# A change to a kernel

A Trainium2 kernel in raw Bass. Each change is traced through the code before it is run; then its result is given, and at the end why.

## The inputs

From the reference program:

~~~python
D_MODEL = 1024
BATCH = 1
SEQ = 256
DEPTH = 1
CHUNK = 64
MIX_WIDTH = D_MODEL
ATT_WIDTH = D_MODEL // 2
HD = 64
N_Q = ATT_WIDTH // HD
N_KV = 2
GROUP = N_Q // N_KV
ML_WIDTH = MIX_WIDTH - ATT_WIDTH
ML_H = 4
ML_D = ML_WIDTH // ML_H
CONV_W = 4
ROPE_THETA = 10000.0
ATT_Q_W = N_Q * HD
ATT_KV_W = N_KV * HD
IN_SIZES = (ATT_Q_W, ATT_KV_W, ATT_KV_W, ML_WIDTH, ML_WIDTH, ML_WIDTH, ML_WIDTH, ML_H, ML_H)
IN_WIDTH = ATT_Q_W + 2 * ATT_KV_W + 4 * ML_WIDTH + 2 * ML_H
N_MEM = 256
MEM_HEADS = 4
MEM_HD = D_MODEL // MEM_HEADS
N_EXPERTS = 32
TOP_K = 4
D_FF = D_MODEL
SWIGLU_LIMIT = 7.0
SWIGLU_ALPHA = 1.702
MOE_BLOCK = 256
DEEPNORM_ALPHA = (2.0 * DEPTH) ** 0.25
DEEPNORM_BETA = (8.0 * DEPTH) ** -0.25
LN_EPS = 1e-5
kernel_name = 'hybrid_swa_mlstm_moe_encoder_layer'
_drawn_inputs = setup_inputs
def setup_inputs(seed: int = 0) -> dict:
    key = jax.random.key(seed)
    ks = iter(jax.random.split(key, 32))
    nrm = lambda shape: jax.random.normal(next(ks), shape, jnp.float32)
    L = DEPTH
    beta = DEEPNORM_BETA
    col_scale = np.concatenate([
        np.ones(ATT_Q_W + ATT_KV_W), np.full(ATT_KV_W, beta),
        np.ones(2 * ML_WIDTH), np.full(ML_WIDTH, beta), np.ones(ML_WIDTH + 2 * ML_H)]).astype(np.float32)
    return {
        'x': nrm((BATCH, SEQ, D_MODEL)),
        'mem': nrm((BATCH, N_MEM, D_MODEL)),
        'w_in': nrm((L, D_MODEL, IN_WIDTH)) * (D_MODEL ** -0.5) * jnp.asarray(col_scale),
        'conv_w': nrm((L, CONV_W, 2 * ML_WIDTH)) * (CONV_W ** -0.5),
        'conv_b': 0.02 * nrm((L, 2 * ML_WIDTH)),
        'attn_sinks': 0.5 * nrm((L, N_Q)),
        'b_igate': 0.1 * nrm((L, ML_H)),
        'b_fgate': jnp.linspace(3.0, 6.0, ML_H)[None, :] + 0.1 * nrm((L, ML_H)),
        'mlstm_norm_w': 1.0 + 0.02 * nrm((L, ML_WIDTH)),
        'w_out': nrm((L, MIX_WIDTH, D_MODEL)) * (MIX_WIDTH ** -0.5) * beta,
        'ln1_g': 1.0 + 0.02 * nrm((L, D_MODEL)),
        'ln1_b': 0.02 * nrm((L, D_MODEL)),
        'w_cq': nrm((L, D_MODEL, D_MODEL)) * (D_MODEL ** -0.5),
        'w_ck': nrm((L, D_MODEL, D_MODEL)) * (D_MODEL ** -0.5),
        'w_cv': nrm((L, D_MODEL, D_MODEL)) * (D_MODEL ** -0.5) * beta,
        'w_co': nrm((L, D_MODEL, D_MODEL)) * (D_MODEL ** -0.5) * beta,
        'ln2_g': 1.0 + 0.02 * nrm((L, D_MODEL)),
        'ln2_b': 0.02 * nrm((L, D_MODEL)),
        'w_router': nrm((L, D_MODEL, N_EXPERTS)) * (D_MODEL ** -0.5),
        'b_router': 0.01 * nrm((L, N_EXPERTS)),
        'w_gu': nrm((L, N_EXPERTS, D_MODEL, 2 * D_FF)) * (D_MODEL ** -0.5) * beta,
        'b_gu': 0.02 * nrm((L, N_EXPERTS, 2 * D_FF)),
        'w_down': nrm((L, N_EXPERTS, D_FF, D_MODEL)) * (D_FF ** -0.5) * beta,
        'b_down': 0.02 * nrm((L, N_EXPERTS, D_MODEL)),
        'ln3_g': 1.0 + 0.02 * nrm((L, D_MODEL)),
        'ln3_b': 0.02 * nrm((L, D_MODEL)),
    }
def setup_inputs(seed=0):
    import zlib
    import numpy as np
    out = dict(_drawn_inputs(seed))
    spreads = {}
    factors = {'conv_b': 8.0,
     'attn_sinks': 56.068,
     'b_igate': 64.0,
     'mlstm_norm_w': 23.522,
     'b_router': 7.414,
     'b_gu': 8.0,
     'b_down': 6.277,
     'ln3_g': 8.03,
     'ln3_b': 7.986}
    for name, (base, spread) in spreads.items():
        noise = np.random.default_rng([zlib.crc32(name.encode()), seed]).standard_normal(out[name].shape)
        drawn = base * np.exp(spread * noise) if base else spread * noise
        out[name] = __import__('jax').numpy.asarray(drawn.astype(out[name].dtype))
    for name, factor in factors.items():
        out[name] = (out[name] * factor).astype(out[name].dtype)
    return out
~~~

## The kernel

This version passes the check below. Parts that the changes do not touch are left out, as marked.

~~~python
from contextlib import ExitStack
import concourse.bass as bass
from concourse import mybir
F32 = mybir.dt.float32
BF16 = mybir.dt.bfloat16
I32 = mybir.dt.int32
U32 = mybir.dt.uint32
ALU = mybir.AluOpType
ACT = mybir.ActivationFunctionType
AX_X = mybir.AxisListType.X
P = 128
D = 1024
SEQ = 256
TT = SEQ // P
# ... lines 15 to 27 left out
N_EXP = 32
TOP_K = 4
# ... lines 30 to 41 left out
SLOTS = 32
GROUPS = P // SLOTS
Q = D // GROUPS
MAX_PASSES = N_EXP + (SEQ * TOP_K) // (SLOTS + 1) + 2
EXP_CHUNKS = 6
UNROLL = 2
LOOPS = N_EXP // UNROLL
SLOT = 4096
RING = 12
FRONT_SLOTS = 6
PIECES = ["akav", "mq", "mk", "mo", "mv", "aq", "ck0", "ck1", "cv1", "wo0", "wo1", "cv0", "cq0", "cq1", "co0", "co1"]
# ... lines 53 to 55 left out
HEAVY_AT = RANK_AT.index(UNROLL)
UNITS_PER_EXPERT = EXP_CHUNKS // 2
# ... lines 58 to 68 left out
def layer_program(nc, x, memT, x_kv, w_mq, w_in, conv_p, early, early_par, late, w_out, ln_p, ln2_cols, w_cq, w_ck, w_cv, w_co,
                  w_router, b_router, w_gu, b_gu, w_down, b_down, out):
    with ExitStack() as ctx:
# ... lines 72 to 83 left out
        wk = sb("wk", [P, 3424])
        psum = [ctx.enter_context(nc.psum_tensor(f"bank{i}", [P, 512], F32)) for i in range(8)]
        def slot_words(i):
            return ring[:, i * SLOT:(i + 1) * SLOT]
        half = SLOT // 2
        S6, S7, S8, S9, S10, S11 = (slot_words(i) for i in range(6, 12))
        memV = S8[:, 0:half].rearrange("p (t n) -> p t n", t=2)
        ebuf = S8[:, half:SLOT]
        memK = S9[:, 0:half].rearrange("p (k t) -> p k t", k=KT)
        memT_sb = S9[:, half:SLOT].rearrange("p (k t) -> p k t", k=KT)
        qbuf = S10[:, 0:half]
        early_c = S10[:, half:half + E_W]
        head = ring[:, RING * SLOT - KT * HEAD_W:].rearrange("p (k n) -> p k n", k=KT)
        xk, kv_w = head[:, :, 0:SEQ], head[:, :, SEQ:HEAD_W]
        tT = S11[:, 0:half].rearrange("p (k t) -> p k t", k=KT)
# ... lines 99 to 104 stand in the diff
        cqT = qbuf.rearrange("p (m t) -> p m t", m=8)
        decay = ebuf[:, 0:1536].rearrange("p (b h t) -> p b h t", b=3, h=ML_H)
        av = ebuf[:, 1536:2048].rearrange("p (c d) -> p c d", c=4)
        cPT = ebuf.rearrange("p (m h t) -> p m h t", m=2, h=MEM_H)
        cP = S10[:, half:SLOT].rearrange("p (h t m) -> p h t m", h=MEM_H, t=TT)
        sigq = S6[:, 0:2048].rearrange("p (m t) -> p m t", m=8)
        prob = S6[:, 0:2048].rearrange("p (t h k) -> p t h k", t=TT, h=N_Q)
        probT = S6[:, 2048:4096].rearrange("p (t h q) -> p t h q", t=TT, h=N_Q)
        row_parts = S6[0:ROWS, 2048:2560].bitcast(BF16).rearrange("p (t h s) -> p t h s", t=TT, h=ML_H)
        value_parts = S6[:, 2560:2572].bitcast(BF16)
        rest = S6[:, 2576:2592].rearrange("p (i c) -> p i c", i=2)
        ident_b, ones_b = S6[:, 2592:2656].bitcast(BF16), S6[:, 2656:2720].bitcast(BF16)
# ... lines 117 to 134 left out
        bdown3 = route_c[:, 0:4 * P].bitcast(BF16)
# ... lines 136 to 179 left out
        xg = wk[:, 0:256].rearrange("p (b g s) -> p b g s", b=2, g=GROUPS)
        xg_second = sm[:, 0:256].rearrange("p (b g s) -> p b g s", b=2, g=GROUPS)
        xrows = wk[:, 256:256 + Q]
# ... lines 183 to 190 left out
        actT = wk[:, 1920:1920 + 2 * P].rearrange("p (b g s) -> p b g s", b=2, g=GROUPS)
# ... lines 192 to 198 left out
        ysb = wk[:, 2176:2688]
        onehot = wk[:, 2176:2432].rearrange("p (j e) -> p j e", j=8)
        tmp8 = wk[:, 2432:2688].rearrange("p (j e) -> p j e", j=8)
        scatT = wk[:, 2688:2944]
        no_rows = wk[:, 2688:2944].bitcast(BF16)
        own_count, keys, beaten, placed, pos_row, earlier, npass_row, npass_own = (wk[:, 512 + 32 * i:544 + 32 * i] for i in range(8))
# ... lines 205 to 213 left out
        first, last = wk[:, 2960:2961], wk[:, 2961:2962]
# ... lines 215 to 246 left out
        lst = sm[:, 220:244].rearrange("p (t c s) -> p t c s", t=TT, c=2)
# ... lines 248 to 256 left out
        unit_landed = [sem(f"unit_landed{i}") for i in range(UNROLL * UNITS_PER_EXPERT)]
        slot_landed = {i: sem(f"slot_landed{i}") for i in (*range(FRONT_SLOTS), *range(FRONT_SLOTS, RING, 2))}
# ... lines 259 to 291 left out
        osel_ready, bias_used = sem("osel_ready"), sem("bias_used")
        centred, scaled_rows, lnm_ready = sem("centred"), sem("scaled_rows"), sem("lnm_ready")
        high_ready, high_taken = sem("high_ready"), sem("high_taken")
        bdown_split, bdown_moved = sem("bdown_split"), sem("bdown_moved")
        chunk_used = [sem(f"chunk_used{c}") for c in range(EXP_CHUNKS)]
        hot_ready, hotg_ready, gath_done, xg_ready = sem("hot_ready"), sem("hotg_ready"), sem("gath_done"), sem("xg_ready")
        gcl_ready, sgm_ready, act_ready = sem("gcl_ready"), sem("sgm_ready"), sem("act_ready")
        scT_done, scT_ready, aT_done, aT_ready = sem("scT_done"), sem("scT_ready"), sem("aT_done"), sem("aT_ready")
        y_ready, scattered = sem("y_ready"), sem("scattered")
        xrows_ready, xgT_done = sem("xrows_ready"), sem("xgT_done")
# ... lines 302 to 304 left out
        half_landed, quarter_landed = sem("half_landed"), sem("quarter_landed")
        y_low = sem("y_low")
        weighted, spread_ready, scale_ready, shifted = sem("weighted"), sem("spread_ready"), sem("scale_ready"), sem("shifted")
# ... lines 308 to 316 left out
        def chunk_slot(u, c):
            return UNIT_SLOT[u * UNITS_PER_EXPERT + c // 2] + c % 2
        front_loads = [len(range(s, len(PIECES), FRONT_SLOTS)) - (s == 0) if s < FRONT_SLOTS else 0 for s in range(RING)]
# ... lines 320 to 350 left out
        def _(sp):
# ... lines 352 to 354 left out
            def load_piece(n, piece):
# ... lines 356 to 359 left out
                sp.dma_start(slot_view(s, width), columns(w, c0, width)).then_inc(slot_landed[s], 16)
            for piece in LOAD_ORDER:
                if piece == "mq":
                    mq_words = slot_words(front_slot("mq")[0])
                    sp.dma_start(mq_words[:, 0:half], w_mq[:, 0:half]).then_inc(mq_half, 16)
                    sp.dma_start(mq_words[:, half:SLOT], w_mq[:, half:SLOT]).then_inc(slot_landed[front_slot("mq")[0]], 16)
# ... lines 366 to 370 left out
            def load_piece_of_expert(e, c):
                src = w_gu[e, c // 2] if c < 4 else w_down[e]
                landed = unit_landed[e * UNITS_PER_EXPERT + c // 2] if c % 2 else slot_landed[chunk_slot(e, c)]
                sp.dma_start(slot_words(chunk_slot(e, c)), src[:, (c % 2) * SLOT:(c % 2) * SLOT + SLOT]).then_inc(landed, 16)
            def load_unit(e, u, i):
                at = UNIT_SLOT[u * UNITS_PER_EXPERT + i] * SLOT
                src = w_gu[bass.ds(e, 1), i].rearrange("o p n -> (o p) n") if i < 2 else w_down[bass.ds(e, 1)].rearrange("o p n -> (o p) n")
                sp.dma_start(ring[:, at:at + 2 * SLOT], src).then_inc(unit_landed[u * UNITS_PER_EXPERT + i], 16)
# ... lines 379 to 399 left out
            def load_last_pieces(e, i, used):
                at = UNIT_SLOT[UNITS_PER_EXPERT + i]
                src = w_gu[bass.ds(e, 1), i].rearrange("o p n -> (o p) n") if i < 2 else w_down[bass.ds(e, 1)].rearrange("o p n -> (o p) n")
                sp.wait_ge(chunk_used[2 * i], used)
                sp.nop(nofuse=True)
                sp.dma_start(slot_words(at), src[:, 0:SLOT]).then_inc(slot_landed[at], 16)
                sp.wait_ge(chunk_used[2 * i + 1], used)
                sp.nop(nofuse=True)
                done = unit_landed[UNITS_PER_EXPERT + i]
                if i < 2:
                    sp.dma_start(slot_words(at + 1), src[:, SLOT:2 * SLOT]).then_inc(done, 16)
                else:
                    cuts = (0, half, half + half // 2, SLOT)
                    for lo, hi, landed in zip(cuts, cuts[1:], (half_landed, quarter_landed, done)):
                        sp.dma_start(slot_words(at + 1)[:, lo:hi], src[:, SLOT + lo:SLOT + hi]).then_inc(landed, 16)
            def load_later(e0, ending=False):
                passes_till = [sp.value_load(cum_i[0:1, bass.ds(e0 + (u - UNROLL), 1)], min_val=1, max_val=MAX_PASSES) for u in range(UNROLL)]
                experts = [sp.value_load(eid_i[0:1, bass.ds(e0 + u, 1)], min_val=0, max_val=N_EXP - 1) for u in range(UNROLL)]
                for u in range(UNROLL):
                    for i in range(UNITS_PER_EXPERT):
# ... lines 420 to 422 left out
                        sp.wait_ge(chunk_used[2 * i], passes_till[u])
                        sp.wait_ge(chunk_used[2 * i + 1], passes_till[u])
                        sp.nop(nofuse=True)
                        load_unit(experts[u], u, i)
            def load_in_pieces(e, u, i, used):
                at = UNIT_SLOT[u * UNITS_PER_EXPERT + i]
                src = w_gu[bass.ds(e, 1), i].rearrange("o p n -> (o p) n") if i < 2 else w_down[bass.ds(e, 1)].rearrange("o p n -> (o p) n")
                for h in range(2):
                    sp.wait_ge(chunk_used[2 * i + h], used)
                    sp.nop(nofuse=True)
                    landed = unit_landed[u * UNITS_PER_EXPERT + i] if h else slot_landed[at]
                    sp.dma_start(slot_words(at + h), src[:, h * SLOT:h * SLOT + SLOT]).then_inc(landed, 16)
# ... lines 435 to 448 left out
            sp.wait_ge(chunk_used[0], sp.value_load(cum_i[0:1, N_EXP - UNROLL:N_EXP - UNROLL + 1], min_val=1, max_val=MAX_PASSES))
            sp.dma_start(ln3p, ln_p[2:3].to_broadcast([P, 2 * D])).then_inc(ln_landed[2], 16)
# ... lines 451 to 455 left out
            sp.dma_start(out[P:2 * P, 512:D], res[:, 1, 512:D]).then_inc(stored, 16)
            sp.wait_ge(final_ready, 2)
            sp.dma_start(out[0:P, 512:D], normal_rows[:, 512:D]).then_inc(stored, 16)
            sp.wait_ge(stored, 32 * TT)
        @block.gpsimd
        def _(pool):
            steps_done = [0]
            def link(ins):
                steps_done[0] += 1
                ins.then_inc(pool_step, 1)
                pool.wait_ge(pool_step, steps_done[0])
# ... lines 467 to 477 left out
            low = slice(2 * N_EXP, P)
            link(nc.gpsimd.tensor_copy(bgu3[low, :], bgu_rest[low, :]))
            link(nc.gpsimd.tensor_tensor(bgu_raw[low, :], bgu_rest[low, :], bgu3[low, :], ALU.subtract))
            nc.gpsimd.tensor_copy(bgu3[low, :], bgu_raw[low, :]).then_inc(bgu_split, 1)
# ... lines 482 to 491 left out
            nc.gpsimd.memset(scatT, 0.0).then_inc(scT_ready, 1)
# ... lines 493 to 498 left out
            for i in range(2):
                s, n = front_slot(f"cv{i}")
                pool.wait_ge(slot_landed[s], 16 * n)
# ... lines 502 to 522 left out
            nc.gpsimd.tensor_tensor(low_cols, low_cols, lnp[:, D:D + 512], ALU.add).then_inc(x2_ready, 1)
            pool.wait_ge(tables_ready, 1)
            nc.gpsimd.tensor_copy(bdown3, bdown_parts).then_inc(bdown_moved, 1)
        @block.tensor
        def _(pe):
            mm = nc.tensor.matmul
# ... lines 529 to 535 left out
            def landed(piece):
                s, n = front_slot(piece)
                pe.wait_ge(slot_landed[s], 16 * n)
                return slot_view(s, SOURCE[piece][2])
            def project_T(u, rhs, between=None):
# ... lines 541 to 547 left out
                for m in range(4):
                    if between and m == 3:
                        between()
                    if u == "mq" and m == 2:
                        pe.wait_ge(slot_landed[front_slot(u)[0]], 16)
# ... lines 553 to 564 left out
            for k in range(KT):
# ... lines 566 to 568 left out
                for t in range(TT):
                    ins = mm(b1[:, VG * t:VG * t + VG], xk[:, k, t * P:(t + 1) * P], w[:, k, P:KV_W], start=k == 0 and t == 0, stop=k == KT - 1,
                             skip_group_check=True)
# ... lines 572 to 578 left out
            mm(psum[4][:, 20:24], tri, logf[:, 1, :], start=False, stop=True).then_inc(cum_ready, 1)
            def turn_parts(n):
                pe.wait_ge(parts_ready, n)
                mm(psum[7][0:ROWS, 0:P], value_parts, ident_b, start=True, stop=True).then_inc(turned, 1)
# ... lines 583 to 788 left out
            def add_rows(t, d):
                mm(psum[2 * t + d][:], scaled_ident, res[:, t, d * 512:(d + 1) * 512], start=False, stop=False, skip_group_check=True)
# ... lines 791 to 824 left out
            mm(psum[5][:], rstd_diag, res[:, 1, 512:D], start=False, stop=True).then_inc(high_ready, 1)
# ... lines 826 to 829 left out
            mm(psum[4][:, 32:64], strict, selm[:, 1, :], start=False, stop=True).then_inc(rank_ready, 1)
# ... lines 831 to 833 left out
            pe.wait_ge(scT_ready, 1)
            open_sum(0, 0)
            def strip(bank, g):
                return psum[bank][SLOTS * g:SLOTS * g + SLOTS, :]
            def gather(first=False):
                for t in range(TT):
                    if first and t == 1:
                        pe.wait_ge(x2_ready, 1)
                        pe.wait_ge(high_taken, 1)
                    for g in range(GROUPS):
                        ins = mm(strip(6, g)[:, 0:Q], hot[:, t, :], res[:, t, Q * g:Q * g + Q],
                                 start=t == 0, stop=t == 1, skip_group_check=True)
                ins.then_inc(gath_done, 1)
            def transpose_gathered():
# ... lines 848 to 863 stand in the diff
            sel = osel.to_broadcast([P, SLOTS])
            def half_columns(cols, g):
                return cols.rearrange("p (h n) -> p h n", h=2)[:, :, Q * g:Q * g + Q]
            def hidden(bank, g):
                return strip(bank, g).rearrange("p (h n) -> p h n", h=2)
            def open_hidden(bank):
                for g in range(GROUPS):
                    mm(hidden(bank, g), sel, half_columns(bgu3[:], g), start=True, stop=False, skip_group_check=True)
            def gate_and_up(bank, rows, words, c):
                w = words.rearrange("p (j n) -> p j n", j=2)
                for kk in range(2):
                    for g in range(GROUPS):
                        ins = mm(hidden(bank, g), rows[:, kk, c, :], half_columns(w[:, kk, :], g), start=False, stop=2 * c + kk == KT - 1,
                                 skip_group_check=True)
                return ins
            def transpose_gates(j):
                pe.wait_ge(hotg_ready, j + 1)
                for t in range(TT):
                    ins = nc.tensor.transpose(psum[7][:, t * P:(t + 1) * P], hotg[:, t].rearrange("p f s -> p (f s)"), ident)
                ins.then_inc(scT_done, 1)
            def transpose_act(j):
                pe.wait_ge(act_ready, j + 1)
                for b in range(2):
                    ins = nc.tensor.transpose(psum[4][:, b * P:(b + 1) * P], act.rearrange("p (q b) -> p b q", b=2)[:, b, :], ident)
                ins.then_inc(aT_done, 1)
            def open_rows():
                for d in range(2):
                    ins = mm(strip(7, 2 * d), sel, bdown3[:, 512 * d:512 * d + 512], start=True, stop=False, skip_group_check=True)
                ins.then_inc(bias_used, 1)
# ... lines 893 to 905 stand in the diff
            passes = pe.alloc_register("passes")
            pe.reg_mov(passes, 0)
            pe.wait_ge(order_ready, 1)
            passes_of_first = pe.value_load(npass_i[0:1, 0:1], min_val=1, max_val=SEQ // SLOTS)
# ... lines 910 to 925 stand in the diff
                    return slot_words(s)
                pe.wait_ge(aT_ready, j + 1)
                pe.wait_ge(osel_ready, j + 1)
# ... lines 929 to 936 stand in the diff
                scatter()
                transpose_gates(j)
                transpose_act(j)
                pe.wait_ge(hot_ready, j + 2)
                gather()
                pe.wait_ge(aT_ready, j + 2)
# ... lines 943 to 971 stand in the diff
                    s = chunk_slot(u, c)
                    if c % 2 == 0:
                        pe.wait_ge(slot_landed[s], 16 * (front_loads[s] + loads))
                        pe.wait_ge(unit_landed[u * UNITS_PER_EXPERT + c // 2], it * 16 + 16)
                    return slot_words(s)
                pe.wait_ge(aT_ready, j + 1)
                pe.wait_ge(osel_ready, j + 1)
                pe.wait_ge(xg_ready, j + 1)
                open_hidden(4)
                pe.wait_ge(hot_ready, j + 2)
                gather()
                w = chunk(0)
                gate_and_up(4, xg, w, 0).then_inc(chunk_used[0], 1)
                pe.wait_ge(xrows_ready, j + 2)
                transpose_gathered()
                open_hidden(6)
                pe.wait_ge(xg_ready, j + 2)
                gate_and_up(6, xg_second, w, 0).then_inc(chunk_used[0], 1)
                pe.wait_ge(y_ready, j + 1)
                pe.wait_ge(scT_ready, j + 1)
                scatter()
                transpose_gates(j)
                for c in range(1, 4):
                    w = chunk(c)
                    gate_and_up(4, xg, w, c).then_inc(chunk_used[c], 1)
                    gate_and_up(6, xg_second, w, c).then_inc(chunk_used[c], 1)
                transpose_act(j)
                pe.wait_ge(aT_ready, j + 2)
                pe.wait_ge(scT_ready, j + 2)
                open_rows()
                low, high = chunk(4), chunk(5)
                for g in range(GROUPS):
                    ins = down_both(low, high, g)
                ins.then_inc(chunk_used[5], 1)
                pe.wait_ge(y_ready, j + 2)
# ... lines 1007 to 1009 left out
                pe.wait_ge(hot_ready, j + 3)
                gather()
                pe.wait_ge(aT_ready, j + 3)
                pe.wait_ge(osel_ready, j + 2)
                pe.wait_ge(scT_ready, j + 3)
                open_rows()
                for g in range(GROUPS):
                    if g == 2:
                        pe.wait_ge(xrows_ready, j + 3)
                        transpose_gathered()
                    ins = down_both(low, high, g)
                ins.then_inc(chunk_used[5], 1)
                pe.reg_add(passes, passes, 2)
            def keep_warm(n):
                for _ in range(n):
# ... lines 1025 to 1033 stand in the diff
            with pe.Fori(0, passes_at(slice(1, 2), 2), 2):
                two_passes(0, 1, 1)
            heavy_turn = HEAVY_AT // UNROLL
            with pe.Fori(1, heavy_turn) as it:
                for u in range(UNROLL):
                    all_passes(it, u)
            for u in range(UNROLL):
                if u == HEAVY_AT % UNROLL:
                    with pe.Fori(0, passes_at(slice(HEAVY_AT, HEAVY_AT + 1), 2), 2):
                        two_passes(heavy_turn, u, 2)
                else:
                    all_passes(heavy_turn, u)
# ... lines 1046 to 1060 stand in the diff
                mm(psum[6 + i][:], ident, shifts[:, 512 * i:512 * i + 512], start=True, stop=False)
            keep_warm(5)
            pe.wait_ge(spread_ready, 2)
            for i in range(2):
                pe.wait_ge(weighted, i + 1)
                mm(psum[6 + i][:], rstd_last, res[:, 0, 512 * i:512 * i + 512], start=False, stop=True).then_inc(shifted, 1)
        @block.scalar
        def _(act_e):
            steps_done = [0]
            af = nc.scalar.activation
            def link(ins):
                steps_done[0] += 1
                ins.then_inc(act_step, 1)
                act_e.wait_ge(act_step, steps_done[0])
# ... lines 1075 to 1088 left out
            af(av[CHUNK:P, 2, :], vals[0:CHUNK, 1, :], ACT.Copy).then_inc(taken["akav"], 1)
            wait_taken(act_e, "akav")
            SWAP = [(32 * i, 32 * (i ^ 1)) for i in range(4)]
            for d, o in SWAP:
                af(akrot[d:d + 32, :], akT[o:o + 32, CHUNK:], ACT.Copy).then_inc(krot_ready, 1)
            act_e.wait_ge(slot_landed[front_slot("mq")[0]], 16)
# ... lines 1095 to 1106 left out
            def take_T(u, dst, which=(0, 1)):
                wait_unit(act_e, u)
                for i in which:
                    af(dst[:, 2 * i:2 * i + 2, :], unit_banks(u)[i][:].rearrange("p (m t) -> p m t", m=2), ACT.Copy).then_inc(taken[u], 1)
# ... lines 1111 to 1120 left out
            for d, o in SWAP:
                af(qrot[d:d + 32], aqT[o:o + 32], ACT.Copy).then_inc(qrot_ready, 1)
# ... lines 1123 to 1126 left out
            def copy_values(t, bank):
                af(mv1[:, t, :, 0:P], bank[:].rearrange("p (h d) -> p h d", h=ML_H), ACT.Copy).then_inc(mo_copied, 1)
            act_e.wait_ge(mo_product, 1)
            af(sigo[:, 0, :], psum[2][:], ACT.Copy).then_inc(mo_copied, 1)
# ... lines 1131 to 1155 left out
            def take_products(u, stages):
                wait_unit(act_e, u)
                for stage, bank in zip(stages, unit_banks(u)):
                    af(stage, bank[:], ACT.Copy).then_inc(taken[u], 1)
            take_products("cvA", [values[0][0]])
            for t in range(TT):
                act_e.wait_ge(pT_ready, t + 1)
                for i in range(2):
                    af(probT[:, t, 4 * i:4 * i + 4, :], psum[4 + 2 * t + i][:].rearrange("p (h q) -> p h q", h=4), ACT.Copy).then_inc(pT_read, 1)
# ... lines 1165 to 1169 left out
            def take_transposed(u, t, halves):
                wait_unit(act_e, u)
                for i in halves:
                    af(tT[:, 4 * i:4 * i + 4, t * P:(t + 1) * P], unit_banks(u)[i][:].rearrange("p (k t) -> p k t", k=4), ACT.Copy).then_inc(taken[u], 1)
            act_e.wait_ge(wo_product, 4)
            act_e.dma_start(lnp, ln_p[0:1].to_broadcast([P, 2 * D])).then_inc(ln_landed[0], 16)
# ... lines 1176 to 1183 left out
            def copy_query(t, i, bank):
                af(queries[t][i], bank[:].rearrange("p (m t) -> p m t", m=4), ACT.Copy).then_inc(cq_copied, 1)
# ... lines 1186 to 1200 left out
            for h in range(MEM_H):
                act_e.wait_ge(cpT_ready, h + 1)
                af(cPT[:, :, h, :], psum[4 + h][:].rearrange("p (m t) -> p m t", m=2), ACT.Copy).then_inc(cpT_read, 1)
# ... lines 1204 to 1206 left out
            act_e.dma_start(lnp, ln_p[1:2].to_broadcast([P, 2 * D])).then_inc(ln_landed[1], 16)
# ... lines 1208 to 1210 left out
            af(tT[:, 0:4, P:2 * P], unit_banks("x2T1")[0][:].rearrange("p (k t) -> p k t", k=4), ACT.Copy).then_inc(low_taken, 1)
            rstd(TT, 1)
            wait_unit(act_e, "x2T1")
            af(tT[:, 4:8, P:2 * P], unit_banks("x2T1")[1][:].rearrange("p (k t) -> p k t", k=4), ACT.Copy).then_inc(taken["x2T1"], 1)
            act_e.wait_ge(centred, 1)
            act_e.wait_ge(rstd_ready, 2)
            af(res[:, 1, 0:512], res[:, 1, 0:512], ACT.Copy, scale=lrs[:, 1:2]).then_inc(scaled_rows, 1)
            af(rstd_diag, ident, ACT.Copy, scale=lrs[:, 1:2]).then_inc(spread_ready, 1)
            act_e.wait_ge(high_ready, 1)
            af(res[:, 1, 512:D], psum[5][:], ACT.Copy).then_inc(high_taken, 1)
            act_e.wait_ge(gath_done, 1)
            af(xrows, psum[6][:, 0:Q], ACT.Copy).then_inc(xrows_ready, 1)
            act_e.wait_ge(xgT_done, 1)
            af(wk[:, 0:2 * P], psum[5][:, 0:2 * P], ACT.Copy).then_inc(xg_ready, 1)
# ... lines 1225 to 1229 left out
            def passes_till(place, least):
                return act_e.value_load(cum_i[0:1, place:place + 1], min_val=least, max_val=MAX_PASSES - N_EXP + least)
            def sigmoid(j):
                act_e.wait_ge(gcl_ready, j + 1)
                af(sgm, gcl, ACT.Sigmoid, scale=SWIGLU_ALPHA).then_inc(sgm_ready, 1)
            def gates(j):
                act_e.wait_ge(scT_done, j + 1)
                af(scatT, psum[7][:, 0:SEQ], ACT.Copy).then_inc(scT_ready, 1)
            def gathered(j, columns):
                act_e.wait_ge(gath_done, j + 1)
                af(xrows, psum[6][:, 0:Q], ACT.Copy).then_inc(xrows_ready, 1)
# ... lines 1241 to 1250 stand in the diff
                gathered(j + 1, wk[:, 0:2 * P])
                rows_out(j)
            def two_passes(j):
                gathered(j + 1, sm[:, 0:2 * P])
                gates(j)
                sigmoid(j)
                sigmoid(j + 1)
                rows_out(j)
                gates(j + 1)
                gathered(j + 2, wk[:, 0:2 * P])
                rows_out(j + 1)
            till_first = passes_till(0, 1)
            with act_e.Fori(0, till_first) as j:
                one_pass(j)
            till_second = passes_till(1, 3)
            with act_e.Fori(till_first, till_second, 2) as j:
                two_passes(j)
            till_heavy = passes_till(HEAVY_AT - 1, HEAVY_AT + 1)
            with act_e.Fori(till_second, till_heavy) as j:
                one_pass(j)
# ... lines 1271 to 1278 stand in the diff
            act_e.wait_ge(scale_ready, 1)
            af(rstd_last, ident, ACT.Copy, scale=lrs[:, 0:1]).then_inc(spread_ready, 1)
            for i in range(2):
                act_e.wait_ge(shifted, i + 1)
                af(normal_rows[:, 512 * i:512 * i + 512], psum[6 + i][:], ACT.Copy).then_inc(final_ready, 1)
        @block.vector
        def _(dve):
            steps_done = [0]
            v = nc.vector
            def link(ins):
                steps_done[0] += 1
                ins.then_inc(dve_step, 1)
                dve.wait_ge(dve_step, steps_done[0])
# ... lines 1292 to 1307 left out
            v.tensor_copy(akT[:, CHUNK:], unit_banks("akav")[0][:, 0:SEQ]).then_inc(taken["akav"], 1)
# ... lines 1309 to 1375 left out
            for nm in ("mo", "mv"):
                s, n = front_slot(nm)
                dve.wait_ge(slot_landed[s], 16 * n)
# ... lines 1379 to 1421 left out
            def add_values(t, bank):
                vals = mv1[:, t, :, 0:P]
                v.tensor_tensor(vals, vals, bank[:].rearrange("p (h d) -> p h d", h=ML_H), ALU.add).then_inc(mo_added, 1)
# ... lines 1425 to 1464 left out
            for piece in ("wo0", "wo1"):
                s, n = front_slot(piece)
                dve.wait_ge(slot_landed[s], 16 * n)
# ... lines 1468 to 1472 left out
            def statistics(t):
# ... lines 1474 to 1476 left out
                v.bn_aggr(lag[:, t, :], lst[:, t].rearrange("p c s -> p (c s)")).then_inc(var_ready, 1)
# ... lines 1478 to 1524 left out
            v.bn_aggr(lag[:, 0, :], lst[:, 0].rearrange("p c s -> p (c s)")).then_inc(var_ready, 1)
# ... lines 1526 to 1536 left out
            v.bn_aggr(lag[:, 1, :], lst[:, 1].rearrange("p c s -> p (c s)")).then_inc(var_ready, 1)
            for t in range(TT):
                normalise(t, 0, normed)
            for piece in ("cq0", "cq1"):
                s, n = front_slot(piece)
                dve.wait_ge(slot_landed[s], 16 * n)
# ... lines 1543 to 1555 left out
            def add_query(t, i, bank):
                v.tensor_tensor(queries[t][i], queries[t][i], bank[:].rearrange("p (m t) -> p m t", m=4), ALU.add).then_inc(cq_added, 1)
# ... lines 1558 to 1568 left out
            v.tensor_copy(osel, first_sel).then_inc(osel_ready, 1)
            for piece in ("co0", "co1"):
                s, n = front_slot(piece)
                dve.wait_ge(slot_landed[s], 16 * n)
# ... lines 1573 to 1642 left out
            v.scalar_tensor_tensor(out=res[:, 0, :], in0=res[:, 0, :], scalar=lrs[:, 0:1], in1=lnp[:, D:2 * D], op0=ALU.mult, op1=ALU.add).then_inc(normed, 1)
# ... lines 1644 to 1648 left out
            v.bn_aggr(lag[:, 1, :], lst[:, 1].rearrange("p c s -> p (c s)")).then_inc(var_ready, 1)
# ... lines 1650 to 1677 left out
            v.tensor_tensor(hot, hot, bc(selm[:, :, 0:1], [P, TT, SLOTS]), ALU.mult).then_inc(hot_ready, 1)
# ... lines 1679 to 1682 left out
            v.memset(nwt[:, 14:15], 0.0).then_inc(aT_ready, 1)
# ... lines 1684 to 1728 left out
            v.tensor_scalar(nwt[:, 12:13], rel[:, 0:1], 0.0, None, ALU.mult).then_inc(y_ready, 1)
# ... lines 1730 to 1734 left out
            def sum_tokens():
                for t in range(TT):
                    ins = v.reduce_sum(hot[:, t, :], eq[:, t].rearrange("p k s -> p s k"), AX_X)
                ins.then_inc(hot_ready, 1)
# ... lines 1739 to 1746 left out
            def mark_expert(chain):
                chain(v.tensor_scalar(began, first, 0.0, None, ALU.is_le))
                v.scalar_tensor_tensor(out=osel, in0=last, scalar=0.0, in1=began, op0=ALU.is_gt, op1=ALU.mult).then_inc(osel_ready, 1)
# ... lines 1750 to 1756 left out
            dve.wait_ge(bdown_moved, 1)
            dve.wait_ge(tables_ready, 1)
            def passes_till(place, least):
                return dve.value_load(cum_i[0:1, place:place + 1], min_val=least, max_val=MAX_PASSES - N_EXP + least)
            STEPS = 7
            loop_base = steps_done[0]
            def one_pass(j, bank=4):
                count = [0]
                def chain(ins):
                    count[0] += 1
                    ins.then_inc(dve_step, 1)
                    dve.wait_ge(dve_step, j * STEPS + (loop_base + count[0]))
                dve.wait_ge(gath_done, j + 1)
                mark_tokens(chain)
                sum_tokens()
                dve.wait_ge(chunk_used[3], j + 1)
                v.tensor_scalar(gcl, psum[bank][:, 0:Q], LIMIT, None, ALU.min).then_inc(gcl_ready, 1)
                chain(v.tensor_scalar(ucl, psum[bank][:, Q:2 * Q], LIMIT, -LIMIT, ALU.min, ALU.max))
                dve.wait_ge(sgm_ready, j + 1)
                chain(v.tensor_tensor(sgm, sgm, gcl, ALU.mult))
                v.scalar_tensor_tensor(out=act, in0=ucl, scalar=1.0, in1=sgm, op0=ALU.add, op1=ALU.mult).then_inc(act_ready, 1)
                dve.wait_ge(aT_done, j + 1)
                v.tensor_copy(actT, psum[4][:, 0:2 * P].rearrange("p (b g s) -> p b g s", b=2, g=GROUPS)).then_inc(aT_ready, 1)
                dve.wait_ge(scT_done, j + 1)
                dve.wait_ge(hot_ready, j + 2)
                mark_gates(chain)
                dve.wait_ge(bias_used, j + 1)
                mark_expert(chain)
                assert count[0] == STEPS
            till_first = passes_till(0, 1)
            with dve.Fori(0, till_first) as j:
                one_pass(j)
            till_second = passes_till(1, 3)
            with dve.Fori(till_first, till_second, 2) as j:
                one_pass(j)
                one_pass(j + 1, bank=6)
            till_heavy = passes_till(HEAVY_AT - 1, HEAVY_AT + 1)
            with dve.Fori(till_second, till_heavy) as j:
                one_pass(j)
            past_heavy = passes_till(HEAVY_AT, HEAVY_AT + 3)
# ... lines 1797 to 1824 stand in the diff
            dve.wait_ge(scale_ready, 1)
            for i in range(2):
                c = slice(512 * i, 512 * i + 512)
                v.scalar_tensor_tensor(out=res[:, 1, c], in0=res[:, 1, c], scalar=lrs[:, 1:2], in1=ln3p[:, D + 512 * i:D + 512 * i + 512], op0=ALU.mult,
                                       op1=ALU.add).then_inc(last_ready, 1)
def tables():
    import numpy as np
    f = np.float32
    inv = (f(1.0) / (f(10000.0) ** (np.arange(0, HD, 2, dtype=f) / f(HD)))).astype(f)
    ang = np.arange(SEQ, dtype=f)[:, None] * inv[None, :]
# ... lines 1835 to 1892 left out
~~~

## The check

Each version is built for the chip and then run in the instruction-level simulator with its race detector on. The run must end, and the outputs must be finite and agree with the reference within bounds. A version can fail by a data race, a semaphore race, a deadlock, NaN or inf, wrong values, a read of memory that it has not written, or a refusal by the build. The simulator fills memory that was never written with NaN and refuses most reads of bytes that still belong to an earlier tile.

## Change 1, to the kernel above

~~~diff
--- before.py
+++ after.py
@@ -99,6 +99,7 @@
         lnp = S11[:, half:SLOT]
         ln3p = S6[:, 0:2 * D]
         normal_rows, rstd_last = S6[:, 2 * D:3 * D], S6[:, 3 * D:3 * D + P]
+        ysb_high = S6[:, 3 * D + P:3 * D + P + 512]
         aqT = qbuf[:, 0:1024].rearrange("p (m t) -> p m t", m=4)
         mqT = qbuf[:, 1024:2048].rearrange("p (m t) -> p m t", m=4)
         hm = qbuf[:, 1024:2048].rearrange("p (t h d) -> p t h d", t=TT, h=ML_H)
@@ -848,16 +849,14 @@
                 for b in range(2):
                     ins = nc.tensor.transpose(psum[5][:, b * P:(b + 1) * P], xrows.rearrange("p (q b) -> p b q", b=2)[:, b, :], ident)
                 ins.then_inc(xgT_done, 1)
-            def scatter(last=None):
+            def scatter():
                 for t in range(TT):
                     for d in range(2):
-                        if last is not None and t == 0:
-                            pe.wait_ge((y_low, y_ready)[d], last + d)
                         r = slice(64 * d, 64 * d + 64)
-                        ins = mm(psum[2 * t + d][:], scatT[r, t * P:(t + 1) * P], ysb[r, :], start=False, stop=last is not None,
-                                 skip_group_check=True)
-                        if last is not None:
-                            ins.then_inc(scattered, 1)
+                        mm(psum[2 * t + d][:], scatT[r, t * P:(t + 1) * P], ysb[r, :], start=False, stop=False, skip_group_check=True)
+            def scatter_half(t, d):
+                y = (ysb, ysb_high)[d]
+                mm(psum[2 * t + d][:], scatT[:, t * P:(t + 1) * P], y, start=False, stop=True, skip_group_check=True).then_inc(scattered, 1)
             pe.wait_ge(hot_ready, 1)
             gather(first=True)
             wait_taken(pe, "logit")
@@ -893,13 +892,22 @@
             def down(words, g, d):
                 wd = words.rearrange("p (g b n) -> p g b n", g=GROUPS, b=2)
                 for b in range(2):
-                    ins = mm(strip(7, 2 * d + b), actT[:, b, g, :], wd[:, g, b, :], start=g == 0 and b == 1, stop=g == GROUPS - 1, skip_group_check=True)
+                    ins = mm(strip(7, 2 * d + b), actT[:, b, g, :], wd[:, g, b, :], start=g == 0 and b == 1, stop=g == GROUPS - 1,
+                             skip_group_check=True)
                 if d == 0 and g == GROUPS - 1:
                     ins.then_inc(chunk_used[4], 1)
                 return ins
             def down_both(low, high, g):
                 down(low, g, 0)
                 return down(high, g, 1)
+            def open_half(bank, d):
+                return mm(strip(bank, 0), sel, bdown3[:, 512 * d:512 * d + 512], start=True, stop=False, skip_group_check=True)
+            def down_half(bank, words, g):
+                wd = words.rearrange("p (g b n) -> p g b n", g=GROUPS, b=2)
+                for b in range(2):
+                    f = 2 * (g % 2) + b
+                    ins = mm(strip(bank, f), actT[:, b, g, :], wd[:, g, b, :], start=g < 2 and f > 0, stop=g >= 2, skip_group_check=True)
+                return ins
             open_sum(0, 1)
             open_sum(1, 0)
             pe.wait_ge(bgu_split, 1)
@@ -910,16 +918,10 @@
             pe.wait_ge(xrows_ready, 1)
             transpose_gathered()
             open_sum(1, 1)
-            def expert_pass(it, u, loads, ending=False):
+            def expert_pass(it, u, loads):
                 j = pe.snap(passes, min_val=0, max_val=MAX_PASSES)
                 def chunk(c):
                     s = chunk_slot(u, c)
-                    if ending and c >= 2:
-                        if c % 2 == 0:
-                            pe.wait_ge(slot_landed[s], 16 * (front_loads[s] + 3))
-                        else:
-                            pe.wait_ge(unit_landed[u * UNITS_PER_EXPERT + c // 2], it * 16 + 16)
-                        return slot_words(s)
                     if c % 2 == 0:
                         pe.wait_ge(slot_landed[s], 16 * (front_loads[s] + loads))
                         pe.wait_ge(unit_landed[u * UNITS_PER_EXPERT + c // 2], it * 16 + 16)
@@ -929,8 +931,6 @@
                 open_hidden(4)
                 pe.wait_ge(xg_ready, j + 1)
                 for c in range(4):
-                    if ending and c > 1:
-                        keep_warm(4)
                     gate_and_up(4, xg, chunk(c), c).then_inc(chunk_used[c], 1)
                 pe.wait_ge(y_ready, j + 1)
                 pe.wait_ge(scT_ready, j + 1)
@@ -943,29 +943,67 @@
                 pe.wait_ge(scT_ready, j + 2)
                 pe.wait_ge(bdown_moved, 1)
                 open_rows()
-                low = chunk(4)
-                if ending:
-                    for g in range(GROUPS):
-                        down(low, g, 0)
-                    pe.wait_ge(xrows_ready, j + 2)
-                    transpose_gathered()
-                    high = slot_words(chunk_slot(u, 5))
-                    pe.wait_ge(half_landed, 16)
-                    down(high, 0, 1)
-                    down(high, 1, 1)
-                    pe.wait_ge(quarter_landed, 16)
-                    down(high, 2, 1)
-                    chunk(5)
-                    ins = down(high, 3, 1)
-                else:
-                    high = chunk(5)
-                    for g in range(GROUPS):
-                        if g == 2:
-                            pe.wait_ge(xrows_ready, j + 2)
-                            transpose_gathered()
-                        ins = down_both(low, high, g)
+                low, high = chunk(4), chunk(5)
+                for g in range(GROUPS):
+                    if g == 2:
+                        pe.wait_ge(xrows_ready, j + 2)
+                        transpose_gathered()
+                    ins = down_both(low, high, g)
                 ins.then_inc(chunk_used[5], 1)
                 pe.reg_add(passes, passes, 1)
+            def last_expert_pass(it, u):
+                j = pe.snap(passes, min_val=0, max_val=MAX_PASSES)
+                e = pe.snap(ended, min_val=0, max_val=SEQ // SLOTS - 1)
+                def chunk(c):
+                    s = chunk_slot(u, c)
+                    if c < 2:
+                        if c == 0:
+                            pe.wait_ge(slot_landed[s], 16 * (front_loads[s] + 2))
+                            pe.wait_ge(unit_landed[u * UNITS_PER_EXPERT], it * 16 + 16)
+                    elif c % 2 == 0:
+                        pe.wait_ge(slot_landed[s], 16 * (front_loads[s] + 3))
+                    elif c == 3:
+                        pe.wait_ge(unit_landed[u * UNITS_PER_EXPERT + 1], it * 16 + 16)
+                    return slot_words(s)
+                pe.wait_ge(aT_ready, j + 1)
+                pe.wait_ge(osel_ready, j + 1)
+                pe.wait_ge(y_ready, j + 1)
+                open_hidden(4)
+                pe.wait_ge(xg_ready, j + 1)
+                for c in range(4):
+                    if c == 3:
+                        keep_warm(4)
+                    gate_and_up(4, xg, chunk(c), c).then_inc(chunk_used[c], 1)
+                transpose_gates(j)
+                transpose_act(j)
+                pe.wait_ge(hot_ready, j + 2)
+                gather()
+                pe.wait_ge(aT_ready, j + 2)
+                pe.wait_ge(scT_ready, j + 2)
+                pe.wait_ge(bdown_moved, 1)
+                open_half(7, 0)
+                open_half(4, 1).then_inc(bias_used, 1)
+                low, high = chunk(4), chunk(5)
+                for g in range(GROUPS):
+                    ins = down_half(7, low, g)
+                ins.then_inc(chunk_used[4], 1)
+                pe.wait_ge(xrows_ready, j + 2)
+                transpose_gathered()
+                pe.wait_ge(half_landed, 16)
+                down_half(4, high, 0)
+                down_half(4, high, 1)
+                pe.wait_ge(y_low, e + 1)
+                scatter_half(0, 0)
+                pe.wait_ge(quarter_landed, 16)
+                down_half(4, high, 2)
+                pe.wait_ge(unit_landed[u * UNITS_PER_EXPERT + 2], it * 16 + 16)
+                down_half(4, high, 3).then_inc(chunk_used[5], 1)
+                scatter_half(1, 0)
+                pe.wait_ge(y_ready, j + 2)
+                scatter_half(0, 1)
+                scatter_half(1, 1)
+                pe.reg_add(passes, passes, 1)
+                pe.reg_add(ended, ended, 1)
             def two_passes(it, u, loads):
                 j = pe.snap(passes, min_val=0, max_val=MAX_PASSES)
                 def chunk(c):
@@ -1025,9 +1063,9 @@
                     mm(psum[5][:, Q:2 * Q], ident, late_c[:, 0:Q], start=True, stop=True)
             def passes_at(place, least=1):
                 return pe.value_load(npass_i[0:1, place], min_val=least, max_val=SEQ // SLOTS)
-            def all_passes(it, u, ending=False):
+            def all_passes(it, u):
                 with pe.Fori(0, passes_at(bass.ds(it * UNROLL + u, 1))):
-                    expert_pass(it, u, 2, ending)
+                    expert_pass(it, u, 2)
             with pe.Fori(0, passes_of_first):
                 expert_pass(0, 0, 1)
             pe.wait_ge(tables_ready, 1)
@@ -1046,15 +1084,19 @@
             with pe.Fori(heavy_turn + 1, LOOPS - 1) as it:
                 for u in range(UNROLL):
                     all_passes(it, u)
-            for u in range(UNROLL):
-                if u == UNROLL - 1:
-                    for t in range(TT):
-                        for d in range(2):
-                            add_rows(t, d)
-                all_passes(LOOPS - 1, u, ending=u == UNROLL - 1)
-            total = pe.snap(passes, min_val=1, max_val=MAX_PASSES)
-            pe.wait_ge(scT_ready, total + 1)
-            scatter(last=total)
+            for u in range(UNROLL - 1):
+                all_passes(LOOPS - 1, u)
+            for t in range(TT):
+                for d in range(2):
+                    add_rows(t, d)
+            before_last = pe.snap(passes, min_val=1, max_val=MAX_PASSES)
+            pe.wait_ge(y_ready, before_last + 1)
+            pe.wait_ge(scT_ready, before_last + 1)
+            scatter()
+            ended = pe.alloc_register("ended")
+            pe.reg_mov(ended, 0)
+            with pe.Fori(0, passes_at(slice(N_EXP - 1, N_EXP))):
+                last_expert_pass(LOOPS - 1, UNROLL - 1)
             shifts = ln3p[:, D:2 * D]
             pe.wait_ge(ln_landed[2], 16)
             for i in range(2):
@@ -1241,10 +1283,8 @@
                 act_e.wait_ge(xgT_done, j + 1)
                 af(columns, psum[5][:, 0:2 * P], ACT.Copy).then_inc(xg_ready, 1)
             def rows_out(j):
-                act_e.wait_ge(chunk_used[4], j + 1)
-                af(ysb[0:64], psum[7][0:64, :], ACT.Copy).then_inc(y_low, 1)
                 act_e.wait_ge(chunk_used[5], j + 1)
-                af(ysb[64:P], psum[7][64:P, :], ACT.Copy).then_inc(y_ready, 1)
+                af(ysb, psum[7][:], ACT.Copy).then_inc(y_ready, 1)
             def one_pass(j):
                 sigmoid(j)
                 gates(j)
@@ -1271,8 +1311,20 @@
             past_heavy = passes_till(HEAVY_AT, HEAVY_AT + 3)
             with act_e.Fori(till_heavy, past_heavy, 2) as j:
                 two_passes(j)
-            with act_e.Fori(past_heavy, passes_till(N_EXP - 1, N_EXP + 2)) as j:
+            till_last = passes_till(N_EXP - 2, N_EXP + 1)
+            with act_e.Fori(past_heavy, till_last) as j:
                 one_pass(j)
+            with act_e.Fori(till_last, passes_till(N_EXP - 1, N_EXP + 2)) as j:
+                sigmoid(j)
+                gates(j)
+                act_e.wait_ge(gath_done, j + 2)
+                af(xrows, psum[6][:, 0:Q], ACT.Copy).then_inc(xrows_ready, 1)
+                act_e.wait_ge(chunk_used[4], j + 1)
+                af(ysb, psum[7][:], ACT.Copy).then_inc(y_low, 1)
+                act_e.wait_ge(xgT_done, j + 2)
+                af(wk[:, 0:2 * P], psum[5][:, 0:2 * P], ACT.Copy).then_inc(xg_ready, 1)
+                act_e.wait_ge(chunk_used[5], j + 1)
+                af(ysb_high, psum[4][:], ACT.Copy).then_inc(y_ready, 1)
             nc.scalar.preload_act_table_set(EXP_LN)
             rstd(2 * TT, 0)
             rstd(2 * TT, 1)
@@ -1797,28 +1849,39 @@
             with dve.Fori(till_heavy, past_heavy, 2) as j:
                 one_pass(j)
                 one_pass(j + 1, bank=6)
-            with dve.Fori(past_heavy, passes_till(N_EXP - 1, N_EXP + 2)) as j:
+            till_last = passes_till(N_EXP - 2, N_EXP + 1)
+            with dve.Fori(past_heavy, till_last) as j:
                 one_pass(j)
+            spread, spread_low = dve.alloc_register("spread"), dve.alloc_register("spread_low")
+            dve.reg_mov(spread, 0)
+            dve.reg_mov(spread_low, 0)
+            with dve.Fori(till_last, passes_till(N_EXP - 1, N_EXP + 2)) as j:
+                one_pass(j)
+                before = dve.snap(spread, min_val=0, max_val=4 * SEQ // SLOTS)
+                for t in range(TT):
+                    dve.wait_ge(scattered, before + (t + 1))
+                    v.bn_stats(lst[:, t, 0, :], psum[2 * t][:])
+                dve.reg_add(spread_low, spread, 2)
+                dve.reg_add(spread, spread, 4)
+            low_halves = dve.snap(spread_low, min_val=2, max_val=4 * SEQ // SLOTS)
             tail = [0]
             def link(ins):
                 tail[0] += 1
                 ins.then_inc(tail_step, 1)
                 dve.wait_ge(tail_step, tail[0])
             for t in range(TT):
-                for i in range(2):
-                    dve.wait_ge(scattered, 2 * t + i + 1)
-                    ins = v.bn_stats(lst[:, t, i, :], psum[2 * t + i][:])
-                link(ins)
+                dve.wait_ge(scattered, low_halves + (t + 1))
+                link(v.bn_stats(lst[:, t, 1, :], psum[2 * t + 1][:]))
                 v.bn_aggr(lag[:, t, :], lst[:, t].rearrange("p c s -> p (c s)")).then_inc(var_ready, 1)
             dve.wait_ge(ln_landed[2], 16)
             def centre(t, i):
                 c = slice(512 * i, 512 * i + 512)
                 return v.scalar_tensor_tensor(out=res[:, t, c], in0=psum[2 * t + i][:], scalar=lag[:, t, 0:1], in1=ln3p[:, c], op0=ALU.subtract, op1=ALU.mult)
             dve.wait_ge(var_ready, 2 * TT + TT)
-            for i in range(2):
-                centre(0, i).then_inc(weighted, 1)
+            centre(0, 0).then_inc(weighted, 1)
             dve.wait_ge(lnlog_ready, 2 * TT + TT)
             newton(lrs, lag[:, :, 1], 2, nwt[:, 8:10]).then_inc(scale_ready, 1)
+            centre(0, 1).then_inc(weighted, 1)
             for i in range(2):
                 ins = centre(1, i)
             link(ins)
~~~

### Trace

**Step 1. The hunks.**
- `ysb_high = S6[:, 3200:3712]`, fp32 [128, 512].
- `scatter` loses `last`. New `scatter_half(t, d)`: full-K matmul into bank `2t+d`, increments `scattered`.
- `down` is reformatted. New `open_half` and `down_half` write strips of bank 7 or 4.
- `expert_pass` loses its `ending` branches.
- New `last_expert_pass`, register `ended`, waits on `y_low` at `e + 1`.
- `all_passes` loses `ending`.
- PE tail: `add_rows`, one `scatter()`, then a loop of `last_expert_pass`.
- ACT `rows_out` becomes one copy, and `y_low` leaves it. A new last loop copies bank 7 to `ysb` and bank 4 to `ysb_high`.
- DVE: a new last loop with `bn_stats` of banks 0 and 2, registers `spread` and `spread_low`, changed tail waits, `centre(0, 1)` moved.

**Step 2. `ysb_high` bytes.** `ln3p` is 0:2048, `normal_rows` 2048:3072, `rstd_last` 3072:3200, so 3200:3712 is disjoint and inside 4096. Is S6 still a weight slot being read? `UNIT_SLOT` is left out. The printed `ln3p` load into S6 waits for `chunk_used[0]` at `cum[30]`, which places S6 at chunk 0 of the u = 0 expert. ACT writes `ysb_high` after `chunk_used[5] >= j + 1` of expert 31, later than that. ACT writes it before PE reads it under `y_ready, j + 2`.

**Step 3. `down_half` flags.** `f = 2*(g%2)+b` gives strips 0,1 / 2,3 / 0,1 / 2,3 for g = 0..3. `start` holds for f = 1, 2, 3 at g < 2, and strip 0 is opened by `open_half`. The Trainium skill, "PSUM — Partial Sum Buffer", states that a first matmul clears the bits over the bank only in the quadrants written. Each strip is one quadrant with exactly one start, and all 128 partitions are written before ACT copies the bank. `scatter_half` sums over all 128 rows. `transpose_gates` transposes `hotg` as `(f s)`, 128 columns; `mark_gates` is left out, but the old `scatter` already used both 64-row halves with two strips each. The bias enters once per half.

**Step 4. Bank 4 as the high half.** DVE's last bank-4 read in a pass is the `actT` copy, which increments `aT_ready`. `open_half(4, 1)` follows `aT_ready >= j + 2`. ACT's read of bank 4 increments `y_ready` to j + 2, and the next pass waits for `y_ready, j + 1` with the new j before `open_hidden(4)`. DVE's next read follows `chunk_used[3]`. The bank is closed on all sides.

**Step 5. Bank 7, `ysb`, `scatT`.**
- `transpose_gates(j)` writes bank 7 after `y_ready >= j + 1`. On ACT that copy comes after the `y_low` copy, whose increment PE itself waited for.
- `gates(j)` overwrites `scatT` after `scT_done`, which comes from a PE instruction behind the scatters. The Trainium skill, "TensorE: Matmul & The Clock Gate", states that matmuls end in program order.
- ACT's `ysb` write waits for `chunk_used[4]`, likewise behind the earlier scatters.
- `y_low` is now incremented only in the last loop, so `e + 1` is 1, 2, … as required.
- The scatter before the loop waits for `y_ready` and `scT_ready` at `before_last + 1`. The initial increment plus one per pass gives exactly that. Each last pass scatters its own rows, so none is dropped or doubled.

**Step 6. Weight waits.** For c = 0, 1 the waits are those of the old general branch (+2 and the unit). For c = 2, 4 they are +3. For c = 3 the wait is unit 1. For c = 5 there is none in `chunk`; `half_landed`, `quarter_landed` and unit 2 precede g = 0/1, 2 and 3. `wd` per g is 1024 words, which matches the cuts 0, 2048, 3072, 4096.

**Step 7. Deadlock.** PE needs `xrows_ready j+2` from ACT, which needs `gath_done j+2`, issued earlier. `y_low` needs `chunk_used[4]`, also earlier. `xgT_done j+2` precedes PE's `y_low` wait. DVE `one_pass` needs `bias_used j+1`, given by `open_half(4, 1)`. DVE then waits for `scattered`, which needs nothing further from DVE. No cycle exists.

**Step 8. `scattered` counts.** The order per pass is (0,0), (1,0), (0,1), (1,1). On trip 0, DVE waits for 1 for bank 0 and 2 for bank 2, then `spread_low` = 2 and `spread` = 4. The tail waits for 3 for bank 1 and 4 for bank 3. With n trips the values shift by 4(n−1). They match. With a second trip, PE's next write of bank 0 needs `hot_ready` and `aT_ready` from DVE's next `one_pass`. Those follow the `bn_stats` on DVE with `link`-style `chain` waits in between. A second write of `lst` in that case is separated in the same way.

**Step 9. `bn_aggr` reading `lst[:, t, 0]`.** In the old code `link(ins)` was on the second of two adjacent `bn_stats`, the first having no increment. Now the unincremented `bn_stats` is earlier, and the linked one still completes before `bn_aggr`. The Trainium skill, "VectorE: DVE Perf Modes", states that a semaphore or one intervening DVE op removes the stale read. Both are present.

**Step 10. `centre(0, 1)` moved.** It reads `lag[:, 0]` after the `var_ready` wait and touches nothing that `newton` writes. PE waits for `weighted` 1 and then 2, in the same order. `scale_ready` does not cover `res[:, 0]`; PE is its reader, under `weighted`. PE's writes to banks 6 and 7 in the tail come after `scT`-side and `y_low`/`y_ready j+2` waits, so ACT's reads of both banks are done.

**Step 11. `keep_warm(4)` at c = 3.** It writes bank 5 after `xg_ready >= j + 1`, which ends ACT's read of that bank. The next `transpose_gathered` is on PE. This is ordered.

**Step 12. Accumulation after `stop=True`.** A second trip adds with `start=False` onto banks closed by `stop=True`. The PSUM notes give the last flag no effect on the bits, and `skip_group_check=True` is set. The mid-group DVE read is synchronised as in step 8.

**Step 13. Bounds and builder.** `till_last` has a minimum of 33 for 31 experts, two of them with at least 2 passes, so 33 is reachable and correct. `4 * SEQ // SLOTS` = 32 covers `spread`. `ended` is assigned in the enclosing function before the closure is called. The new registers are a small growth; the number left is not printed. `reg_add(spread_low, spread, 2)` runs before `spread` advances.

**Step 14. Forecast.** No traced access is unordered, and all counts agree. The riskiest new access is reusing bank 4 for the high half, closed by `pe.wait_ge(aT_ready, j + 2)` and the added `pe.wait_ge(y_ready, j + 1)`. The residual risks are the distant `lst` ordering under the race detector and register pressure. The version is expected to pass.

Verdict before the run: it passes the check (chance of passing: 74 in 100).

### Result

The version passed the check. It also gave the right result on a Trainium2 chip.

## Why change 1 passed

A near version failed with a data race:

~~~text
PsumBankConflict: PSUM bank conflict (core 0): Activation READ(bank5) and the earlier PE WRITE(bank5) both use PSUM bank 5, partitions 0-31, and nothing orders them: the earlier instruction is PE instruction #4347 and engine Activation is only synchronized with PE instructions through #4340.
Prior Instruction I-2734 :  PE Matmult out=[dt.float32@bank5_set+256:[[512, 128], [1, 256]]] in=[dt.float32@late_c_set:[[396, 128], [1, 256]], dt.float32@late_c_set:[[396, 128], [1, 128]]] start_tensor_calc=True stop_tensor_calc=True tile_size=(128, 128) tile_position=(0, 0) 
[cut]
~~~

From that version to this one (the hunks that bear on the fault; 2 others are left out):

~~~diff
--- before.py
+++ after.py
@@ -988,4 +988,6 @@
                     ins = down_half(7, low, g)
                 ins.then_inc(chunk_used[4], 1)
+                pe.wait_ge(xrows_ready, j + 2)
+                transpose_gathered()
                 pe.wait_ge(half_landed, 16)
                 down_half(4, high, 0)
@@ -1001,6 +1003,4 @@
                 scatter_half(0, 1)
                 scatter_half(1, 1)
-                pe.wait_ge(xrows_ready, j + 2)
-                transpose_gathered()
                 pe.reg_add(passes, passes, 1)
                 pe.reg_add(ended, ended, 1)
@@ -1322,8 +1322,8 @@
                 act_e.wait_ge(chunk_used[4], j + 1)
                 af(ysb, psum[7][:], ACT.Copy).then_inc(y_low, 1)
+                act_e.wait_ge(xgT_done, j + 2)
+                af(wk[:, 0:2 * P], psum[5][:, 0:2 * P], ACT.Copy).then_inc(xg_ready, 1)
                 act_e.wait_ge(chunk_used[5], j + 1)
                 af(ysb_high, psum[4][:], ACT.Copy).then_inc(y_ready, 1)
-                act_e.wait_ge(xgT_done, j + 2)
-                af(wk[:, 0:2 * P], psum[5][:, 0:2 * P], ACT.Copy).then_inc(xg_ready, 1)
             nc.scalar.preload_act_table_set(EXP_LN)
             rstd(2 * TT, 0)
~~~

The fragile place is bank 5 after the last pass. PE's tail runs `keep_warm(5)`, which writes `psum[5][:, Q:2 * Q]`, and no `xg_ready` wait stands before it. ACT's last read of that bank is `af(wk[:, 0:2 * P], psum[5][:, 0:2 * P], ACT.Copy)`. The columns are disjoint. The message applies the bank rule: two engines on one bank and quadrant need ordering whatever the columns.

In this version ACT issues that read before the `ysb_high` copy that increments `y_ready`, and PE passes `pe.wait_ge(y_ready, j + 2)` before it leaves the loop. ScalarE's queue is a strict FIFO, and the detector accepted this chain.

The near version put `transpose_gathered()` last on PE and the bank 5 read after the `y_ready` increment, so no ACT increment issued after that read held PE's `keep_warm(5)`. The message shows a PE write at `bank5_set+256` from `late_c`, which is the `keep_warm` matmul. #4347 minus #4340 is 7, which fits two `shifts` matmuls plus five warm-ups after the transpose, so the write is likely the last of `keep_warm(5)`.

The kernel before the change was protected the same way: `gathered` came before `rows_out`, and `scatter(last=total)` waited on `y_ready`.

The trace in hindsight. No step examined the deciding pair either. Step 11 checked `keep_warm(4)` against `xg_ready`, and step 10 checked the tail's writes to banks 6 and 7, but `keep_warm(5)` on bank 5 was skipped. The wait that closes it, `y_ready, j + 2`, was cited in step 10 for other banks. Steps 3, 4, 6 and 8 carried the forecast, and their counts hold.

Step 2 inferred the role of S6 without `UNIT_SLOT`. Steps 3, 8 and 10 leaned on the left-out `mark_gates`, `mark_tokens` and `newton`. The result settles the `lst` ordering and register doubts for the trips executed. No message shows whether the last expert took a second trip.

To carry over. When the final loop of a raw Bass kernel is rewritten, list every PSUM bank that PE writes after the loop, warm-up matmuls included. Check that another engine's last read of each bank and quadrant is ordered before PE's write, for instance by an increment that PE waits for, carried by that read or by a later compute instruction of that engine, even where the columns are disjoint.
